# A change to a kernel

A Trainium2 kernel in raw Bass. Each change is traced through the code before it is run; then its result is given, and at the end why.

## The inputs

From the reference program:

~~~python
D_MODEL = 1024
BATCH = 1
SEQ = 512
DEPTH = 2
GRID_W = 64
CTX_LEN = 256
N_MIXERS = 2
N_ATTN_LAYERS = (DEPTH + 1) // 2
N_GLA_LAYERS = DEPTH // 2
ALPHA = (2.0 * DEPTH) ** 0.25
BETA = (8.0 * DEPTH) ** -0.25
LN_EPS = 1e-5
DIFF_HEADS = 8
DIFF_HEAD_DIM = D_MODEL // DIFF_HEADS // 2
Q_BLOCK = 128
ROPE_BASE = 10000.0
ROT_FREQS = DIFF_HEAD_DIM // 4
GLA_HEADS = 4
GLA_DK = D_MODEL // 2 // GLA_HEADS
GLA_DV = D_MODEL // GLA_HEADS
GLA_GATE_RANK = 16
GLA_TAU = 16.0
GLA_CHUNK = 64
N_EXPERTS = 16
N_GROUPS = 4
EXPERTS_PER_GROUP = N_EXPERTS // N_GROUPS
TOP_K = 2
D_EXPERT = D_MODEL // 2
MOE_BLOCK = 128
kernel_name = 'hybrid_diffattn_gla_grouped_moe_prefix'
_drawn_inputs = setup_inputs
def setup_inputs(seed: int = 0) -> dict:
    key = jax.random.key(seed)
    ks = jax.random.split(key, 24)
    def nrm(k, shape, scale):
        return jax.random.normal(k, shape, jnp.float32) * scale
    dk_tot = GLA_HEADS * GLA_DK
    dv_tot = GLA_HEADS * GLA_DV
    return {
        'x': nrm(ks[0], (BATCH, SEQ, D_MODEL), 1.0),
        'c': nrm(ks[1], (BATCH, D_MODEL), 1.0),
        'ctx': nrm(ks[2], (BATCH, CTX_LEN, D_MODEL), 1.0),
        'c_ctx': nrm(ks[3], (D_MODEL,), 1.0),
        'ada_w': nrm(ks[4], (DEPTH, D_MODEL, 6 * D_MODEL), D_MODEL ** -0.5),
        'ada_b': nrm(ks[5], (DEPTH, 6 * D_MODEL), 0.02),
        'ln_g': 1.0 + nrm(ks[6], (DEPTH, 2, D_MODEL), 0.02),
        'ln_b': nrm(ks[7], (DEPTH, 2, D_MODEL), 0.02),
        'attn_w_qkv': nrm(ks[8], (N_ATTN_LAYERS, D_MODEL, 3 * D_MODEL), D_MODEL ** -0.5),
        'attn_w_o': nrm(ks[9], (N_ATTN_LAYERS, D_MODEL, D_MODEL), BETA * D_MODEL ** -0.5),
        'attn_lambda': nrm(ks[10], (N_ATTN_LAYERS, 4, DIFF_HEAD_DIM), 0.1),
        'attn_subln_g': 1.0 + nrm(ks[11], (N_ATTN_LAYERS, 2 * DIFF_HEAD_DIM), 0.02),
        'gla_w_in': nrm(ks[12], (N_GLA_LAYERS, D_MODEL, 2 * dk_tot + 2 * dv_tot), D_MODEL ** -0.5),
        'gla_wg_down': nrm(ks[13], (N_GLA_LAYERS, 2, D_MODEL, GLA_GATE_RANK), D_MODEL ** -0.5),
        'gla_wg_up': nrm(ks[14], (N_GLA_LAYERS, 2, GLA_GATE_RANK, dk_tot), GLA_GATE_RANK ** -0.5),
        'gla_bg': nrm(ks[15], (N_GLA_LAYERS, 2, dk_tot), 0.1),
        'gla_norm_g': 1.0 + nrm(ks[16], (N_GLA_LAYERS, GLA_DV), 0.02),
        'gla_w_o': nrm(ks[17], (N_GLA_LAYERS, dv_tot, D_MODEL), BETA * dv_tot ** -0.5),
        'router_w': nrm(ks[18], (D_MODEL, N_EXPERTS), D_MODEL ** -0.5),
        'router_b': nrm(ks[19], (N_EXPERTS,), 0.01),
        'moe_w_gate': nrm(ks[20], (DEPTH, N_EXPERTS, D_MODEL, D_EXPERT), D_MODEL ** -0.5),
        'moe_w_up': nrm(ks[21], (DEPTH, N_EXPERTS, D_MODEL, D_EXPERT), D_MODEL ** -0.5),
        'moe_w_down': nrm(ks[22], (DEPTH, N_EXPERTS, D_EXPERT, D_MODEL), BETA * D_EXPERT ** -0.5),
    }
def setup_inputs(seed=0):
    import zlib
    import numpy as np
    out = dict(_drawn_inputs(seed))
    spreads = {}
    factors = {'attn_subln_g': 4.037, 'gla_bg': 2.956, 'gla_norm_g': 5.367}
    for name, (base, spread) in spreads.items():
        noise = np.random.default_rng([zlib.crc32(name.encode()), seed]).standard_normal(out[name].shape)
        drawn = base * np.exp(spread * noise) if base else spread * noise
        out[name] = jnp.asarray(drawn.astype(out[name].dtype))
    for name, factor in factors.items():
        out[name] = (out[name] * factor).astype(out[name].dtype)
    return out
~~~

## The kernel

This version passes the check below. Parts that the changes do not touch are left out, as marked.

~~~python
from contextlib import ExitStack
import math
import numpy as np
import concourse.bass as bass
from concourse import mybir
ALU = mybir.AluOpType
ACT = mybir.ActivationFunctionType
F32 = mybir.dt.float32
I32 = mybir.dt.int32
AX = mybir.AxisListType
P = 128
D = 1024
KC = D // P
SEQ, CTX = 512, 256
TOK = SEQ + CTX
LT, CT = SEQ // P, CTX // P
NT = LT + CT
ALPHA = 4.0 ** 0.25
EPS = 1e-5
HEADS, HD = 8, 64
# ... lines 21 to 29 left out
TILES = [NT, LT]
HB = P // 2
NTHR = TOK // HB
POS = NE // 2
RANK_AT = [0, 2, 5, 6, 9, 10, 13, 14, 1, 15, 12, 11, 8, 7, 4, 3]
MAXP = [31, 23]
PADB = MAXP[0] + 3
ROWC = 128
STREAM = [("ada", 0, j) for j in range(4)]
# ... lines 39 to 45 left out
GLA0 = len(STREAM)
# ... lines 47 to 76 left out
LAYER0_COUNTS = {
# ... lines 78 to 89 left out
    "y_all": 1,
    "scat": 192,
# ... lines 92 to 104 stand in the diff
    "lgk": 64,
    "ya_ld0": 64,
# ... lines 107 to 109 left out
def after(l, name, v):
    return v + (LAYER0_COUNTS[name] if l else 0)
def constants():
    ident = np.eye(P, dtype=np.float32)
# ... lines 114 to 129 left out
    cs = np.stack([np.cos(ang), np.sin(ang)], 1).astype(np.float32).reshape(P, 2 * SEQ)
# ... lines 131 to 135 left out
    row = np.zeros((P, ROWC), np.float32)
# ... lines 137 to 144 left out
def build(nc, a, out, consts, dumps=None):
    dumps = dumps or {}
    stack = ExitStack()
    with stack:
        def sb(name, cols, dt=F32, parts=P):
            return stack.enter_context(nc.sbuf_tensor(name, [parts, cols], dt))
        def sem(name):
            return stack.enter_context(nc.semaphore(name))
        def dram(name, shape, dt=F32):
            return nc.dram_tensor(name, shape, dt, kind="Internal").ap()
        ring = sb("ring", RING * SLOT)
        A0, A1, A2, A3 = (sb(f"arena{i}", NT * D) for i in range(4))
# ... lines 157 to 163 stand in the diff
        rowc = cst[:, 4 * P:4 * P + ROWC]
        thr, key0, rank_at, half0, jrow = (rowc[:, 0:NTHR], rowc[:, 12:28], rowc[:, 28:44], rowc[:, 44:60],
                                           rowc[:, 60:60 + MAXP[0]])
        modd = dram("mod_rows", [2, 2, 6 * D])
        pad = dram("expert_rows", [PADB * P, D])
        xsave = dram("x_between_layers", [SEQ, D])
        cur = [0]
        def take(n):
            cur[0] += n
            return sm[:, cur[0] - n:cur[0]]
        c_raw, c_act = take(16), take(16)
        modc = [take(32) for _ in range(2)]
# ... lines 176 to 179 left out
        bst, mv, sd, nmu = take(12), take(2), take(2), take(2)
        W2 = take(12)
# ... lines 182 to 187 stand in the diff
        tabI = idx32[:, 12:135]
        peI, ldI, finI = tabI[:, 0:62], tabI[:, 62:118], tabI[:, 118:123]
# ... lines 190 to 199 left out
        modc_ld = sem("mod_cols_loaded")
        xt_mm = sem("x_transposed")
        ht_l = sem("h_latent_ready")
        ht_c = sem("h_context_ready")
        S = {}
        for n in ("proj_mm", "qraw", "rot_mm", "rope_cos", "rope_done", "ctx_ev", "v_mm", "v_ev",
                  "sc_mm", "sc_half", "maxed", "exped", "pmix", "at_mm", "at_ev_lo", "at_ev_hi", "o_mm", "o_ev",
                  "lam_ld", "lam_a", "lam_b", "rms_sqrt", "dve", "act", "pool",
                  "cs_ld", "xres_ld", "routerw_ld",
# ... lines 209 to 222 stand in the diff
        X = [A2[:, :].rearrange("p (t n) -> p t n", t=NT), A1[:, :].rearrange("p (t n) -> p t n", t=NT)]
        qT = A2[:, 0:4 * TOK].rearrange("p (h t) -> p h t", h=4)
        kT = A2[:, 4 * TOK:8 * TOK].rearrange("p (h t) -> p h t", h=4)
        vA = A3[:, 0:NT * 512].rearrange("p (t n) -> p t n", t=NT)
        PR = [A3[:, NT * 512 + i * 2 * TOK:NT * 512 + (i + 1) * 2 * TOK].rearrange("p (m k) -> p m k", m=2) for i in range(2)]
# ... lines 228 to 233 left out
        ADAT = [[A3[:, 1024:1536]], [half1[:, 0, :], half1[:, 1, :]], [A0[:, 4096 + i * 512:4608 + i * 512] for i in range(3)]]
        ADAB = [[A3[:, 1536:2048]], [half1[:, 2, :], half1[:, 3, :]], [A0[:, 2048 + i * 512:2560 + i * 512] for i in range(3)]]
# ... lines 236 to 242 stand in the diff
        RT = A0[:, 2048:4096]
        xrow = A0[:, 0:D]
        xT = A0[:, D:2 * D].rearrange("p (c t) -> p c t", c=KC)
        gsil, gate = A0[:, 2 * D:2 * D + FE], A0[:, 2 * D + FE:3 * D]
        gT = A0[:, 3 * D:3 * D + FE].rearrange("p (c t) -> p c t", c=4)
        ysb = A0[:, 4 * D:5 * D]
# ... lines 249 to 255 stand in the diff
        R1 = A2[:, 0:LT * D].rearrange("p (t n) -> p t n", t=LT)
        QK = A3[:, 0:4096].rearrange("p (h k t) -> p h k t", h=GH, k=2)
        KX = A3[:, 4096:5120].rearrange("p (h t) -> p h t", h=GH)
# ... lines 259 to 262 left out
        LS = W0[:, 1536:3072].rearrange("p (d t) -> p d t", d=2)
# ... lines 264 to 266 left out
        VARO = A0[:, 1536:2048].rearrange("p (k t) -> p k t", k=4)
        VARD = [A0[:, 2048 + 768 * i:2816 + 768 * i].rearrange("p (k t) -> p k t", k=6) for i in range(2)]
        KXG = A0[:, 3584:4096].rearrange("p (d t) -> p d t", d=2)
# ... lines 270 to 275 left out
        def bcast_row(ap_1d, n):
            return ap_1d.unsqueeze(0).to_broadcast([P, n])
# ... lines 278 to 297 left out
        def expert_stream(eng, l, stream, passed):
            with eng.Fori(1, POS) as m:
                o = 28 * stream - 4
                e = eng.value_load(ldI[0:1, bass.ds(4 * m + o, 1)], min_val=2, max_val=NE - 1)
                for i, done in enumerate(("u_mm", "g_mm", "yd_mm")):
                    r = eng.value_load(ldI[0:1, bass.ds(4 * m + o + 1 + i, 1)], min_val=1, max_val=2 * MAXP[l])
                    eng.wait_ge(L[l][done], r)
                    eng.sem_inc(passed, 1)
                    expert_load(eng, l, i, e, stream)
# ... lines 307 to 325 left out
        def _(sp):
# ... lines 327 to 339 left out
            def store_rows(ph):
                sp.wait_ge(ada_row, (4, 12, 24)[ph])
                for i, tile in enumerate(ADAT[ph]):
                    for q in range(4):
                        l, js, ps = rows_of(ph, i, q)
                        dst = modd[l].rearrange("s (j q n) -> q s j n", q=4, n=P)[q, :, js, :]
                        sp.dma_start(dst, tile[ps, :].rearrange("p (j n) -> p j n", j=4)).then_inc(ada_st[ph], 16)
            def free(p):
                q = before(p)
                kind, l, j = STREAM[q]
                if kind == "moe":
# ... lines 351 to 357 stand in the diff
                    sp.wait_ge(L[1]["rows2_ld"], after(1, "rows2_ld", 48))
                elif kind == "wo":
                    last = turns(l).index(("o", TILES[l] - 1))
                    sp.wait_ge(L[l]["turn_use"], after(l, "turn_use", last + 1))
                else:
                    sp.wait_ge(ring_used, used_value(q))
            def issue(p):
                if p >= RING:
                    free(p)
# ... lines 367 to 372 stand in the diff
                src = a["x"][0][t * P:(t + 1) * P, :] if t < LT else a["ctx"][0][(t - LT) * P:(t - LT + 1) * P, :]
                sp.dma_start(xst[:, t, :], src).then_inc(x_ld, 16)
# ... lines 375 to 394 left out
            for i in (0, 1, 2):
                free(MOE0 + i)
                expert_load(sp, 0, i, 0, 0)
            store_rows(2)
# ... lines 399 to 418 stand in the diff
        def _(pe):
# ... lines 420 to 422 left out
            def ada(n, dst):
# ... lines 424 to 426 left out
                for c in range(KC):
                    for q in range(4):
# ... lines 429 to 445 stand in the diff
            pe.wait_ge(silu_c, 1)
            for n in range(4):
                if n >= 2:
# ... lines 449 to 455 stand in the diff
            for hg in range(2):
                base = 4 + 3 * hg
                if hg:
                    pe.wait_ge(S["o_ev"], NT * 4 * hg)
# ... lines 460 to 617 left out
            def moe(l):
# ... lines 619 to 630 left out
                pe.sem_inc(E["yd_mm"], 1)
# ... lines 632 to 636 left out
                with pe.Fori(0, MAXP[l]) as j:
                    with pe.If(j + 1 < nb):
# ... lines 639 to 674 left out
                        mm.then_inc(E["yd_mm"], 1)
            pe.wait_ge(S["o_ev"], 48)
            pe.wait_ge(ada_row, 24)
# ... lines 678 to 687 stand in the diff
                if h == 0:
# ... lines 689 to 691 left out
                    pe.wait_ge(S["gq_ev"], i - 1)
# ... lines 693 to 699 stand in the diff
                        mm = pe.matmul(bank[2 + i % 2][:, 0:CTX], w[:, c, h * P:(h + 1) * P], hT[:, c, SEQ:TOK],
                                       start=(c == 0), stop=(c == KC - 1))
                    mm.then_inc(S["gk_mm"], 1)
                if h == 3:
                    pe.wait_ge(S["gq_mm"], i + 1)
# ... lines 705 to 712 stand in the diff
            for c in range(KC):
                mm = pe.matmul(bank[1][0:64, 0:CTX], wdn[:, c, :], hT[:, c, SEQ:TOK], start=(c == 0), stop=(c == KC - 1))
# ... lines 715 to 826 left out
            for t in range(LT):
                outputs(GH - 1, t)
# ... lines 829 to 834 stand in the diff
            def link(ins):
                cnt[0] += 1
                ins.then_inc(S["act"], 1)
                act.wait_ge(S["act"], cnt[0])
# ... lines 839 to 848 stand in the diff
            act.activation(lam4[:, 2:4], lam4[:, 0:2], ACT.Exp).then_inc(S["lam_b"], 1)
            context_h(0)
            for hg in range(2):
                if hg:
                    act.wait_ge(S["o_mm"], NT * 4 * hg)
                    act.wait_ge(ada_st[1], 128)
                for i in range(8 * hg, 8 * hg + 8):
                    hb, dst = i % 4, (qT, kT)[(i % 8) // 4]
# ... lines 857 to 866 left out
                scale = float(HD) ** -0.5
# ... lines 868 to 946 left out
            def moe(l):
                E = L[l]
                act.wait_ge(E["tbl"], 1)
                nb = act.value_load(finI[0:1, 2:3], min_val=9, max_val=MAXP[l] + 1)
                def turned(j):
# ... lines 952 to 959 stand in the diff
                turned(0)
                act.dma_start(xrow, pad[P:2 * P, :]).then_inc(E["gath"], 16)
                with act.Fori(0, MAXP[l]) as j:
                    with act.If(j + 1 < nb):
                        for h in range(2):
                            act.wait_ge(E["g_mm"], 2 * j + h + 1)
                            act.activation(gsil[:, h * 256:(h + 1) * 256], gbank[h], ACT.Silu).then_inc(E["silu"], 1)
                        turned(j + 1)
# ... lines 968 to 1006 stand in the diff
            act.wait_ge(S["gd_mm"], 1)
            act.activation(gdT[0:64, 0:SEQ], bank[0][0:64, :], ACT.Copy)
            act.activation(gdT[0:64, SEQ:TOK], bank[1][0:64, 0:CTX], ACT.Copy).then_inc(S["gd_ev"], 1)
# ... lines 1010 to 1016 stand in the diff
                act.activation(dst, bank[6 + n % 2][:, :], ACT.Copy if j < 4 else ACT.Silu).then_inc(S["gv_ev"], 1)
# ... lines 1018 to 1033 left out
            bias = lambda n: bstot[:, n:n + 1]
# ... lines 1035 to 1118 left out
        def _(v):
            cnt = [0]
            def link(ins):
                cnt[0] += 1
                ins.then_inc(S["dve"], 1)
                v.wait_ge(S["dve"], cnt[0])
            def ada(n, src):
# ... lines 1126 to 1128 left out
                cols = slice((m % 4) * P, (m % 4 + 1) * P)
                if m == 0:
                    v.wait_ge(adab_ld[ph], 64 * len(ADAB[ph]))
# ... lines 1132 to 1141 stand in the diff
            v.memset(ADAB[0][0], 0.0).then_inc(S["init"], 1)
            for n in range(4):
# ... lines 1144 to 1148 left out
            for i in range(2):
                ins = v.tensor_tensor_reduce(out=Z[:, i * HD:(i + 1) * HD], in0=lv4[:, 2 * i, :], in1=lv4[:, 2 * i + 1, :], scale=1.0, scalar=0.0,
# ... lines 1151 to 1157 left out
            for hg in range(2):
                for i in range(8 * hg, 8 * hg + 8):
                    hb, dst = i % 4, (qT, kT)[(i % 8) // 4]
# ... lines 1161 to 1224 left out
            def rms_rows(l):
# ... lines 1226 to 1232 left out
                for t in range(n):
# ... lines 1234 to 1236 left out
                    g = normg[l].unsqueeze(1).to_broadcast([P, nh, w])
                    if t == 0:
# ... lines 1239 to 1246 stand in the diff
                link(v.reciprocal(sd[:, col:col + 1], sd[:, col:col + 1]))
                v.scalar_tensor_tensor(nmu[:, col:col + 1], mv[:, 0:1], -1.0, sd[:, col:col + 1], ALU.mult, ALU.mult
                                       ).then_inc(L[l][name_r], 1)
            def mixer_norm(l):
                for t in range(TILES[l]):
# ... lines 1252 to 1254 left out
                    v.wait_ge(L[l]["rows2_ld"], after(l, "rows2_ld", 48 if t < LT else 64))
                    for h in range(2):
                        ins = v.tensor_tensor(Z[:, h * 512:(h + 1) * 512], bank[4 * (t % 2) + h][:, :], gm[:, h * 512:(h + 1) * 512], ALU.mult)
                    ins.then_inc(L[l]["z_done"], 1)
# ... lines 1259 to 1265 stand in the diff
                m = n * 16
                Mv, PM, aff = RT[:, 0:m], RT[:, 96:112 + m], RT[:, 208:208 + m]
# ... lines 1268 to 1310 left out
            def route_2(l):
# ... lines 1312 to 1370 left out
                for s in range(2):
                    ins = v.tensor_reduce(pet[:, :, s], bj[:, s], AX.X, ALU.add)
# ... lines 1373 to 1380 left out
            def moe(l):
# ... lines 1382 to 1384 left out
                def turned(j):
                    v.wait_ge(E["xt"], j + 1)
# ... lines 1387 to 1392 stand in the diff
                        for h in range(2):
                            v.wait_ge(E["silu"], 2 * j + h + 1)
                            cols = slice(h * 256, (h + 1) * 256)
                            v.tensor_tensor(gate[:, cols], bank[3][:, cols], gsil[:, cols], ALU.mult).then_inc(E["gmul"], 1)
                        for h in range(2):
                            v.wait_ge(E["gt_mm"], 2 * j + h + 1)
                            v.tensor_copy(gT[:, 2 * h:2 * h + 2, :], gtbank[h].rearrange("p (c t) -> p c t", c=2)).then_inc(E["gt_ev"], 1)
# ... lines 1400 to 1425 stand in the diff
                v.wait_ge(S["ls_exp"], h + 1)
                bg = bgc[:, 4 * d + h:4 * d + h + 1]
# ... lines 1428 to 1430 left out
                for o, w in [(b * P, P) for b in range(4)] + [(SEQ, CTX)]:
                    src, dst = LS[:, d, o:o + w], gb[:, d, o:o + w]
                    if d:
                        src, dst = src[:, ::-1], dst[:, ::-1]
                    one = ones[:, 0:1].to_broadcast([P, w])
                    ins = v.tensor_tensor_scan(dst, one, src, 0.0, ALU.mult, ALU.add)
# ... lines 1437 to 1520 left out
            mixer_norm(1)
# ... lines 1522 to 1527 stand in the diff
            def link(ins):
                cnt[0] += 1
                ins.then_inc(S["pool"], 1)
                g.wait_ge(S["pool"], cnt[0])
# ... lines 1532 to 1534 left out
            for i in range(16):
                hb, dst = i % 4, (qT, kT)[(i % 8) // 4]
# ... lines 1537 to 1539 left out
                g.tensor_tensor(dst[:, hb, 0:SEQ], qraw[i % 2], cosT, ALU.mult).then_inc(S["rope_cos"], 1)
                if i % 8 == 7:
                    l = i // 8
# ... lines 1543 to 1549 stand in the diff
                w = (P, DV)[l]
                gsrc = (a["attn_subln_g"][0], a["gla_norm_g"][0])[l]
                g.dma_start(normg[l], gsrc.unsqueeze(0).to_broadcast([P, w])).then_inc(L[l]["rows_ld"], 16)
                g.dma_start(rwt, a["router_w"].rearrange("(p c) e -> p c e", c=KC)).then_inc(S["routerw_ld"], 16)
            def mixer_rows(l):
# ... lines 1555 to 1592 left out
                g.wait_ge(E["turn_use"], after(l, "turn_use", turns(l).index(("o", TILES[l] - 1)) + 1))
                for i in (1, 2):
                    expert_load(g, l, i, 1, 1)
            def dispatch(l):
# ... lines 1597 to 1604 stand in the diff
            def gate_weights():
                link(g.memset(wdn, 0.0))
                g.sem_inc(S["wz"], 1)
                for d in range(2):
# ... lines 1609 to 1656 stand in the diff
            dispatch(0)
# ... lines 1658 to 1705 left out
~~~

## The check

Each version is built for the chip and then run in the instruction-level simulator with its race detector on. The run must end, and the outputs must be finite and agree with the reference within bounds. A version can fail by a data race, a semaphore race, a deadlock, NaN or inf, wrong values, a read of memory that it has not written, or a refusal by the build. The simulator fills memory that was never written with NaN and refuses most reads of bytes that still belong to an earlier tile. The race detector takes semaphore waits and drains, with what follows from them, as order. Queue order serves between TensorE's matmuls and transposes, except in the row-tile case below; on another engine it does not order a compute instruction's write after an earlier compute instruction's read, whatever the distance. It also counts as data races, when nothing orders them, two engines on one PSUM bank and 32-partition quadrant, reads included; two matmuls from different row tiles of one tiling mode into one bank and quadrant; and two Pool instructions in which different Q7 cores both read or both write the same 16 partitions, the cores being counted from each operand's start partition. A wait on an engine's compute instruction covers its earlier compute instructions. Most reads of SBUF or PSUM bytes last written under another tensor's name are refused, padding included.

## Change 1, to the kernel above

~~~diff
--- before.py
+++ after.py
@@ -92,13 +92,14 @@
     "mask": 1,
     "rank_mm": 1,
     "dest": 1,
-    "xfin": 6,
+    "xfin": 4,
+    "diag": 1,
+    "pd_mm": 6,
     "z2_done": 6,
     "bn2": 6,
     "ln2_sqrt": 6,
     "ln2_r": 6,
     "ln2_n": 6,
-    "ya_scaled": 6,
     "rows_ld": 16,
     "rows2_ld": 64,
     "rows3_ld": 64,
@@ -157,7 +158,7 @@
         cst = sb("cst", 4 * P + ROWC)
         cs = sb("cos_sin_or_masks", 8 * P)
         U = sb("union_small", 1792)
-        sm = sb("small", 372)
+        sm = sb("small", 388)
         idx32 = sb("idx32", 140, I32)
         bank = [stack.enter_context(nc.psum_tensor(f"bank{i}", [P, 512], F32)) for i in range(8)]
         ident, rot, tri, ones = (cst[:, i * P:(i + 1) * P] for i in range(4))
@@ -182,6 +183,7 @@
         bgc = take(8)
         epst = take(1)
         rb = take(16)
+        lnc = take(16)
         bstot, etot = take(24), take(12)
         ctot = [8, 22]
         destI = idx32[:, 0:12]
@@ -209,14 +211,14 @@
                   "gq_mm", "gq_ev", "gk_mm", "gk_ev", "gv_mm", "gv_ev", "gd_mm", "gd_ev",
                   "gw_ld", "gu_mm", "ls_exp", "ls_done", "lv_arg", "lv_exp", "lv_mul", "lv_mm", "lv_ev",
                   "tl_exp", "tl_done", "kc_exp", "kc_done", "kc_mm", "kc_ev", "st_mm", "st_ev", "off_mm", "off_ev", "go_mm", "go_ev",
-                  "gss", "wz", "router_b_ld", "passed", "bg_ld", "xsave_st", "mask_ld", "init", "outst", "sp_passed"):
+                  "gss", "wz", "router_b_ld", "passed", "xsave_st", "mask_ld", "lnc_ld", "t2_mm", "h2", "init", "outst", "yfill"):
             S[n] = sem(n)
         L = [{n: sem(n) for n in LAYER0_COUNTS}]
         L.append(dict(L[0]))
         for l in range(2):
             L[l].update({n: sem(f"{n}{l}") for n in (
                 "tbl", "gath",
-                "xt", "xt_a", "xt_v", "g_mm", "u_mm", "silu", "gmul", "gt_mm", "gt_ev", "yd_mm", "y_a", "y_v", "y_st", "yfill")})
+                "xt", "xt_a", "xt_v", "g_mm", "u_mm", "silu", "gmul", "gt_mm", "gt_ev", "yd_mm", "y_a", "y_v", "y_st")})
         block = stack.enter_context(nc.Block())
         hT = A0[:, :].rearrange("p (c t) -> p c t", c=KC)
         xst = A1[:, :].rearrange("p (t n) -> p t n", t=NT)
@@ -236,7 +238,8 @@
         oT = [A0[:, i * D:(i + 1) * D].rearrange("p (c t) -> p c t", c=KC) for i in range(2)]
         HF = [[A1[:, t * D:(t + 1) * D] for t in range(NT)], [A2[:, t * D:(t + 1) * D] for t in range(LT)]]
         htmp = A0[:, 2 * D:3 * D]
-        gmc = A0[:, 5 * D:6 * D]
+        gmc = A3[:, 3 * D:4 * D]
+        lng2, lnb2 = A1[:, 0:D], A1[:, D:2 * D]
         scf, shf = A0[:, 4 * D:5 * D], A0[:, 5 * D:6 * D]
         gm, lng, lnb, Z = (A3[:, i * D:(i + 1) * D] for i in range(4))
         lamv = A3[:, 0:4 * HD]
@@ -249,7 +252,9 @@
         gbank = [bank[2][:, 0:256], bank[7][:, 0:256]]
         gtbank = [bank[4][:, 0:256], bank[2][:, 256:512]]
         YB = [A1, A2]
-        yab = [[YB[l][:, (2 * i + k) * D:(2 * i + k + 1) * D] for i in range(3) for k in range(2)] for l in range(2)]
+        yab = [[YB[l][:, i * D:(i + 1) * D] for i in range(6)] for l in range(2)]
+        yab[1] += [A0[:, 0:D], A0[:, D:2 * D]]
+        DIAG = [A3[:, 4 * D + k * P:4 * D + (k + 1) * P] for k in range(2 * NT + 1)]
         normg = [U[:, 256:256 + P], U[:, 256:256 + DV]]
         rwt = U[:, 0:128].rearrange("p (c n) -> p c n", c=KC)
         V1 = A1[:, :].rearrange("p (t n) -> p t n", t=NT)
@@ -351,7 +356,7 @@
                     i = j % 3
                     v = sp.value_load(finI[0:1, (0, 1, 2)[i]:(1, 2, 3)[i]], min_val=8, max_val=2 * MAXP[l] + 2)
                     sp.wait_ge(L[l][("u_mm", "g_mm", "yd_mm")[i]], v)
-                    sp.sem_inc(S["sp_passed"], 1)
+                    sp.sem_inc(S["passed"], 1)
                 elif kind == "gap":
                     sp.wait_ge(S["go_mm"], 16)
                     sp.wait_ge(S["xres_ld"], 16 * (NT + LT))
@@ -367,6 +372,8 @@
                 sp.dma_start(slot(p), src_of(p) if STREAM[p][0] != "moe" else None).then_inc(ring_ld[SLOT_OF[p]], 16)
             for p in range(4):
                 issue(p)
+            for k, name in enumerate(("ln_g", "ln_b")):
+                sp.dma_start(lnc[:, k * KC:(k + 1) * KC], a[name][0, 1].rearrange("(p c) -> p c", c=KC)).then_inc(S["lnc_ld"], 16)
             sp.wait_ge(S["init"], 2)
             load_bias(0)
             for t in range(NT):
@@ -399,20 +406,19 @@
             mod_cols(sp, 1, 2)
             for l in range(2):
                 for p in range(GLA0, MOEBASE[1] if l else GLA0):
-                    if p == GLA0 + 3:
-                        sp.wait_ge(L[0]["z2_done"], NT)
+                    if p == GLA0 + 2:
+                        sp.wait_ge(L[0]["pd_mm"], NT)
                     if STREAM[p][0] != "gap":
                         issue(p)
                     if p == GLA0:
                         sp.wait_ge(S["rope_done"], 16)
-                        for m in range(2):
-                            sp.wait_ge(L[m]["yfill"], 16)
+                        sp.wait_ge(S["yfill"], 32)
                         sp.dma_start(cs[:, :], consts[:, 4 * P + ROWC + 2 * SEQ:NCONST]).then_inc(S["mask_ld"], 16)
                 for i in range(3 if l else 0):
                     free(MOEBASE[l] + i)
                     expert_load(sp, l, i, 0, 0)
                 sp.wait_ge(L[l]["tbl"], 1)
-                expert_stream(sp, l, 0, S["sp_passed"])
+                expert_stream(sp, l, 0, S["passed"])
             for q in range(len(STREAM) - RING, len(STREAM)):
                 sp.wait_ge(ring_ld[SLOT_OF[q]], 16 * loads(q))
         @block.tensor
@@ -429,17 +435,38 @@
                         mm = pe.matmul(dst[32 * q:32 * q + 2, :], cw[:, c, :], w[:, c, q * P:(q + 1) * P],
                                        start=(c == 0), stop=(c == KC - 1))
                 mm.then_inc(ring_used, 1)
-            def transpose_x(l):
-                nl = X[0] if l else xst
+            def transpose_x():
                 for c in range(KC):
                     if c >= 3:
-                        pe.wait_ge(ht_l, KC * l + c - 2)
-                        pe.wait_ge(ht_c, KC * l + c - 2)
+                        pe.wait_ge(ht_l, c - 2)
+                        pe.wait_ge(ht_c, c - 2)
                     for t in range(NT):
                         b = bank[c % 3] if t < LT else bank[3 + c % 3]
                         o = (t % LT) * P
-                        mm = pe.transpose(b[:, o:o + P], nl[:, t, :].rearrange("p (q c) -> p c q", c=KC)[:, c, :], ident)
+                        mm = pe.transpose(b[:, o:o + P], xst[:, t, :].rearrange("p (q c) -> p c q", c=KC)[:, c, :], ident)
                     mm.then_inc(xt_mm, 1)
+            def fetched(l, t):
+                pe.wait_ge(L[l][f"ya_ld{t % 3}"], after(l, f"ya_ld{t % 3}", 32 * (t // 3 + 1)))
+            def weigh(t):
+                fetched(0, t)
+                if t == 0:
+                    pe.wait_ge(L[0]["diag"], 1)
+                if t >= 2:
+                    pe.wait_ge(L[0]["z2_done"], t - 1)
+                for h in range(2):
+                    for k in range(2):
+                        mm = pe.matmul(bank[4 + 2 * (t % 2) + h][:, :], DIAG[k * NT + t], yab[0][2 * (t % 3) + k][:, h * 512:(h + 1) * 512],
+                                       start=(k == 0), stop=(k == 1))
+                mm.then_inc(L[0]["pd_mm"], 1)
+            def turn_x(t):
+                pe.wait_ge(L[0]["ln2_n"], t + 1)
+                if t >= 2:
+                    pe.wait_ge(S["h2"], t - 1 if t < LT else t)
+                b = bank[0:2] if t in (0, 2) else bank[2:4]
+                for c in range(KC):
+                    mm = pe.transpose(b[c // 4][:, (c % 4) * P:(c % 4 + 1) * P],
+                                      X[0][:, t, :].rearrange("p (q c) -> p c q", c=KC)[:, c, :], ident)
+                mm.then_inc(S["t2_mm"], 1)
             pe.wait_ge(const_ld, 48)
             for i in range(2):
                 pe.transpose(bank[6 + i][:, 0:P], ident, ident)
@@ -449,7 +476,7 @@
                     pe.wait_ge(ada_row, n - 1)
                 ada(n, bank[6 + n % 2][:, 0:P])
             pe.wait_ge(x_ld, 16 * NT)
-            transpose_x(0)
+            transpose_x()
             pe.wait_ge(ht_l, KC)
             pe.wait_ge(ht_c, KC)
             k_blk = 0
@@ -678,10 +705,12 @@
             mixer_out(0)
             ranks(0)
             moe(0)
-            pe.wait_ge(L[0]["xfin"], NT)
-            transpose_x(1)
-            pe.wait_ge(ht_l, 2 * KC)
-            pe.wait_ge(ht_c, 2 * KC)
+            weigh(0)
+            weigh(1)
+            for t in range(LT):
+                weigh(t + 2)
+                turn_x(t)
+            pe.wait_ge(S["h2"], LT)
             for i in range(8):
                 part, h = divmod(i, 4)
                 p = GLA0 + part
@@ -693,7 +722,11 @@
                 for c in range(KC):
                     mm = pe.matmul(bank[i % 2][:, :], w[:, c, h * P:(h + 1) * P], hT[:, c, 0:SEQ], start=(c == 0), stop=(c == KC - 1))
                 mm.then_inc(S["gq_mm"], 1)
+                if i < CT:
+                    turn_x(LT + i)
                 if part:
+                    if h == 0:
+                        pe.wait_ge(S["h2"], NT)
                     if h >= 2:
                         pe.wait_ge(S["gk_ev"], h - 1)
                     for c in range(KC):
@@ -705,8 +738,8 @@
                     if part:
                         pe.wait_ge(S["gk_mm"], 4)
                     pe.sem_inc(ring_used, 1)
-            pe.wait_ge(S["gw_ld"], 64)
-            pe.wait_ge(S["wz"], 2)
+            pe.wait_ge(S["gw_ld"], 96)
+            pe.wait_ge(S["wz"], 1)
             pe.wait_ge(S["gq_ev"], 8)
             for c in range(KC):
                 pe.matmul(bank[0][0:64, :], wdn[:, c, :], hT[:, c, 0:SEQ], start=(c == 0), stop=(c == KC - 1))
@@ -829,6 +862,19 @@
             mixer_out(1)
             ranks(1)
             moe(1)
+            pe.wait_ge(L[1]["y_all"], after(1, "y_all", 1))
+            pe.wait_ge(L[1]["diag"], after(1, "diag", 1))
+            for t in range(LT):
+                for h in range(2):
+                    pe.matmul(bank[2 * t + h][:, :], DIAG[2 * LT], X[1][:, t, h * 512:(h + 1) * 512], start=True, stop=False,
+                              skip_group_check=True)
+            for t in range(LT):
+                fetched(1, t)
+                for h in range(2):
+                    for k in range(2):
+                        mm = pe.matmul(bank[2 * t + h][:, :], DIAG[k * LT + t], yab[1][2 * t + k][:, h * 512:(h + 1) * 512],
+                                       start=False, stop=(k == 1), skip_group_check=True)
+                mm.then_inc(L[1]["pd_mm"], 1)
         @block.scalar
         def _(act):
             cnt = [0]
@@ -839,10 +885,10 @@
             act.wait_ge(const_ld, 48)
             act.activation(c_act, c_raw, ACT.Silu).then_inc(silu_c, 1)
             def context_h(l):
-                act.wait_ge(modc_ld, 16 * 2 * (l + 1))
+                act.wait_ge(modc_ld, 16 * 2)
                 mvv = modc[l].rearrange("p (v s c) -> p v s c", v=2, s=2)
                 for c in range(KC):
-                    act.wait_ge(xt_mm, KC * l + c + 1)
+                    act.wait_ge(xt_mm, c + 1)
                     act.activation(hT[:, c, SEQ:TOK], bank[3 + c % 3][:, 0:CTX], ACT.Identity,
                                    bias=mvv[:, 0, 1, c:c + 1], scale=mvv[:, 1, 1, c:c + 1]).then_inc(ht_c, 1)
             act.wait_ge(S["lam_a"], 1)
@@ -952,8 +998,7 @@
                     act.wait_ge(E["xt"], j + 1)
                     act.activation(xT[:, 4:8, :], bank[1][:, :].rearrange("p (c t) -> p c t", c=4), ACT.Copy).then_inc(E["xt_a"], 1)
                 act.sem_inc(E["y_a"], 1)
-                for m in range(2):
-                    act.wait_ge(L[m]["yfill"], 16)
+                act.wait_ge(S["yfill"], 32)
                 act.dma_start(pad[(PADB - 1) * P:, :], X[l][:, 0, :]).then_inc(E["y_st"], 16)
                 act.wait_ge(E["scat"], after(l, "scat", 32 * TILES[l]))
                 act.dma_start(xrow, pad[0:P, :]).then_inc(E["gath"], 16)
@@ -968,39 +1013,58 @@
                         act.dma_start(xrow, pad[bass.ds(j * P + 2 * P, P), :]).then_inc(E["gath"], 16)
                         act.wait_ge(E["yd_mm"], j + 2)
                         act.wait_ge(E["y_st"], 16 * (j + 1))
-                        act.activation(ysb[:, 0:512], bank[5][:, :], ACT.Copy).then_inc(E["y_a"], 1)
+                        if l == 0:
+                            act.activation(ysb[:, 0:512], bank[5][:, :], ACT.Copy).then_inc(E["y_a"], 1)
                         act.wait_ge(E["y_a"], j + 2)
                         act.wait_ge(E["y_v"], j + 2)
                         act.dma_start(pad[bass.ds(j * P, P), :], ysb).then_inc(E["y_st"], 16)
                 stores = act.value_load(finI[0:1, 3:4], min_val=16, max_val=16 * PADB)
                 act.wait_ge(E["y_st"], stores)
                 act.sem_inc(E["y_all"], 1)
-                n = TILES[l]
-                def scale(t):
-                    ya = yab[l][2 * (t % 3)]
-                    name = f"ya_ld{t % 3}"
-                    act.wait_ge(E[name], after(l, name, 32 * (t // 3 + 1)))
-                    act.activation(ya, ya, ACT.Copy, scale=W2[:, t:t + 1]).then_inc(E["ya_scaled"], 1)
-                scale(0)
-                scale(1)
-                for t in range(n):
+                def normal(t):
                     act.wait_ge(E["bn2"], after(l, "bn2", t + 1))
                     if t:
                         act.wait_ge(E["ln2_n"], after(l, "ln2_n", t))
                     act.activation(sd[:, 1:2], mv[:, 1:2], ACT.Sqrt, bias=epst).then_inc(E["ln2_sqrt"], 1)
                     act.wait_ge(E["ln2_r"], after(l, "ln2_r", t + 1))
-                    x = X[l][:, t, :]
-                    act.activation(x, x, ACT.Identity, bias=nmu[:, 1:2], scale=sd[:, 1:2]).then_inc(E["ln2_n"], 1)
-                    if t + 2 < n:
-                        scale(t + 2)
+                    if l == 0:
+                        x = X[0][:, t, :]
+                        act.activation(x, x, ACT.Identity, bias=nmu[:, 1:2], scale=sd[:, 1:2]).then_inc(E["ln2_n"], 1)
+                    else:
+                        for h in range(2):
+                            b = bank[2 * t + h][:, :]
+                            ins = act.activation(b, b, ACT.Identity, bias=nmu[:, 1:2], scale=sd[:, 1:2])
+                        ins.then_inc(E["ln2_n"], 1)
+                if l == 0:
+                    for t in range(NT):
+                        normal(t)
+                        if 1 <= t < LT:
+                            modulated(t - 1)
+                        if t == LT - 1:
+                            modulated(t)
+                else:
+                    for t in range(LT):
+                        normal(t)
+            def modulated(t):
+                s = 0 if t < LT else 1
+                mvv = modc[1].rearrange("p (v s c) -> p v s c", v=2, s=2)
+                if t == 0:
+                    act.wait_ge(S["lnc_ld"], 33)
+                act.wait_ge(S["t2_mm"], t + 1)
+                b = bank[0:2] if t in (0, 2) else bank[2:4]
+                for c in range(KC):
+                    ins = act.activation(hT[:, c, t * P:(t + 1) * P], b[c // 4][:, (c % 4) * P:(c % 4 + 1) * P], ACT.Identity,
+                                         bias=mvv[:, 0, s, c:c + 1], scale=mvv[:, 1, s, c:c + 1])
+                ins.then_inc(S["h2"], 1)
             mixer_out(0)
             moe(0)
-            context_h(1)
             for i in range(8):
                 part, h = divmod(i, 4)
                 act.wait_ge(S["gq_mm"], i + 1)
                 act.activation(QK[:, h, part, :], bank[i % 2][:, :], ACT.Copy, scale=(DK ** -0.5 if part == 0 else 1.0)
                                ).then_inc(S["gq_ev"], 1)
+                if i < CT:
+                    modulated(LT + i)
                 if part:
                     act.wait_ge(S["gk_mm"], h + 1)
                     act.activation(KX[:, h, :], bank[2 + i % 2][:, 0:CTX], ACT.Copy).then_inc(S["gk_ev"], 1)
@@ -1010,7 +1074,7 @@
             inv = 1.0 / TAU
             def project(n):
                 j, t = vr_tiles[n]
-                if j == 4 and t == 0:
+                if n == 0:
                     act.wait_ge(S["xsave_st"], 16 * LT)
                 act.wait_ge(S["gv_mm"], n + 1)
                 dst = (V1 if j < 4 else R1)[:, t, (j % 2) * 512:(j % 2 + 1) * 512]
@@ -1132,10 +1196,10 @@
                 one = 1.0 if j in (2, 3, 8, 9) else 0.0
                 v.scalar_tensor_tensor(ADAT[ph][m // 4][:, cols], src, one, ADAB[ph][m // 4][:, cols], ALU.add, ALU.add).then_inc(ada_row, 1)
             def latent_h(l):
-                v.wait_ge(modc_ld, 16 * 2 * (l + 1))
+                v.wait_ge(modc_ld, 16 * 2)
                 mvv = modc[l].rearrange("p (v s c) -> p v s c", v=2, s=2)
                 for c in range(KC):
-                    v.wait_ge(xt_mm, KC * l + c + 1)
+                    v.wait_ge(xt_mm, c + 1)
                     v.tensor_scalar(hT[:, c, 0:SEQ], bank[c % 3][:, :], mvv[:, 1, 0, c:c + 1], mvv[:, 0, 0, c:c + 1],
                                     ALU.mult, ALU.add).then_inc(ht_l, 1)
             v.memset(epst, EPS).then_inc(S["init"], 1)
@@ -1239,8 +1303,8 @@
                         v.wait_ge(L[l]["rows_ld"], after(l, "rows_ld", 16))
                     v.tensor_tensor(o, o, g, ALU.mult).then_inc(L[l]["on_rdy"], 1)
             def stats(l, t, x, name_bn, name_sqrt, name_r, col):
-                link(v.bn_stats(bst[:, 0:6], x[:, 0:512]))
-                link(v.bn_stats(bst[:, 6:12], x[:, 512:1024]))
+                link(v.bn_stats(bst[:, 0:6], x[0]))
+                link(v.bn_stats(bst[:, 6:12], x[1]))
                 v.bn_aggr(mv, bst.rearrange("p (k s) -> p k s", k=2)).then_inc(L[l][name_bn], 1)
                 v.wait_ge(L[l][name_bn], after(l, name_bn, t + 1))
                 v.wait_ge(L[l][name_sqrt], after(l, name_sqrt, t + 1))
@@ -1259,7 +1323,7 @@
                     v.wait_ge(L[l]["z_done"], after(l, "z_done", t + 1))
                     x = X[l][:, t, :]
                     link(v.scalar_tensor_tensor(x, x, ALPHA, Z, ALU.mult, ALU.add))
-                    stats(l, t, x, "bn", "ln_sqrt", "ln_r", 0)
+                    stats(l, t, (x[:, 0:512], x[:, 512:1024]), "bn", "ln_sqrt", "ln_r", 0)
             def route(l):
                 n = TILES[l]
                 E = L[l]
@@ -1387,6 +1451,24 @@
                     v.tensor_copy(xT[:, 0:4, :], bank[0][:, :].rearrange("p (c t) -> p c t", c=4)).then_inc(E["xt_v"], 1)
                 v.sem_inc(E["y_v"], 1)
                 turned(0)
+                n = TILES[l]
+                for k in range(2 * n):
+                    ins = v.tensor_scalar(DIAG[k], ident, W2[:, k:k + 1], None, ALU.mult)
+                if l:
+                    ins = v.tensor_scalar(DIAG[2 * n], ident, ALPHA, None, ALU.mult)
+                ins.then_inc(E["diag"], 1)
+                if l == 0:
+                    v.wait_ge(S["lnc_ld"], 32)
+                    v.wait_ge(modc_ld, 64)
+                    sh, sc = (modc[1][:, k * 16:(k + 1) * 16].rearrange("p (s c) -> p s c", s=2) for k in range(2))
+                    g, b = (lnc[:, k * KC:(k + 1) * KC].unsqueeze(1).to_broadcast([P, 2, KC]) for k in range(2))
+                    fold = bstot[:, 0:16].rearrange("p (s c) -> p s c", s=2)
+                    link(v.tensor_tensor(fold, sc, b, ALU.mult))
+                    link(v.tensor_tensor(sh, sh, fold, ALU.add))
+                    link(v.tensor_tensor(sc, sc, g, ALU.mult))
+                    v.sem_inc(S["lnc_ld"], 1)
+                else:
+                    v.wait_ge(E["rows3_ld"], after(l, "rows3_ld", 48))
                 with v.Fori(0, MAXP[l]) as j:
                     with v.If(j + 1 < nb):
                         v.wait_ge(E["u_mm"], j + 1)
@@ -1400,26 +1482,45 @@
                         turned(j + 1)
                         v.wait_ge(E["yd_mm"], j + 2)
                         v.wait_ge(E["y_st"], 16 * (j + 1))
-                        v.tensor_copy(ysb[:, 512:1024], bank[6][:, :]).then_inc(E["y_v"], 1)
-                n = TILES[l]
-                for t in range(n):
-                    x = X[l][:, t, :]
-                    ya, yb = yab[l][2 * (t % 3)], yab[l][2 * (t % 3) + 1]
-                    v.wait_ge(E["ya_scaled"], after(l, "ya_scaled", t + 1))
+                        if l == 0:
+                            v.tensor_copy(ysb[:, 512:1024], bank[6][:, :]).then_inc(E["y_v"], 1)
+                        else:
+                            v.tensor_tensor(ysb[:, 0:512], bank[5][:, :], gm[:, 0:512], ALU.mult).then_inc(E["y_a"], 1)
+                            v.tensor_tensor(ysb[:, 512:1024], bank[6][:, :], gm[:, 512:1024], ALU.mult).then_inc(E["y_v"], 1)
+            def combine_0():
+                E = L[0]
+                for t in range(NT):
+                    x, z, gr = X[0][:, t, :], yab[0][2 * (t % 3)], gm if t < LT else gmc
+                    v.wait_ge(E["pd_mm"], t + 1)
                     if t == 0:
-                        v.wait_ge(E["rows3_ld"], after(l, "rows3_ld", 64 if l == 0 else 48))
-                    link(v.scalar_tensor_tensor(ya, yb, W2[:, n + t:n + t + 1], ya, ALU.mult, ALU.add))
-                    v.tensor_tensor(ya, ya, gm if t < LT else gmc, ALU.mult).then_inc(E["z2_done"], 1)
-                    v.wait_ge(E["z2_done"], after(l, "z2_done", t + 1))
-                    link(v.scalar_tensor_tensor(x, x, ALPHA, ya, ALU.mult, ALU.add))
-                    stats(l, t, x, "bn2", "ln2_sqrt", "ln2_r", 1)
+                        v.wait_ge(E["rows3_ld"], 32)
+                    for h in range(2):
+                        cols = slice(h * 512, (h + 1) * 512)
+                        ins = v.tensor_tensor(z[:, cols], bank[4 + 2 * (t % 2) + h][:, :], gr[:, cols], ALU.mult)
+                    ins.then_inc(E["z2_done"], 1)
+                    v.wait_ge(E["z2_done"], t + 1)
+                    link(v.scalar_tensor_tensor(x, x, ALPHA, z, ALU.mult, ALU.add))
+                    stats(0, t, (x[:, 0:512], x[:, 512:1024]), "bn2", "ln2_sqrt", "ln2_r", 1)
+            def combine_1():
+                E = L[1]
+                def scaled(t):
+                    v.wait_ge(E["ln2_n"], after(1, "ln2_n", t + 1))
+                    for h in range(2):
+                        cols = slice(h * 512, (h + 1) * 512)
+                        ins = v.tensor_tensor(X[1][:, t, cols], bank[2 * t + h][:, :], lng[:, cols], ALU.mult)
+                    ins.then_inc(E["z2_done"], 1)
+                for t in range(LT):
+                    v.wait_ge(E["pd_mm"], after(1, "pd_mm", t + 1))
+                    stats(1, t, (bank[2 * t][:, :], bank[2 * t + 1][:, :]), "bn2", "ln2_sqrt", "ln2_r", 1)
+                    if t:
+                        scaled(t - 1)
+                scaled(LT - 1)
             rms_rows(0)
             mixer_norm(0)
             route(0)
             route_2(0)
             moe(0)
-            latent_h(1)
-            v.wait_ge(ht_l, 2 * KC)
+            combine_0()
             v.wait_ge(S["mask_ld"], 16)
             def log_sigmoid(h, d):
                 gb = GB[h % 2]
@@ -1522,6 +1623,7 @@
             route(1)
             route_2(1)
             moe(1)
+            combine_1()
         @block.gpsimd
         def _(g):
             cnt = [0]
@@ -1543,7 +1645,7 @@
                     g.wait_ge(S["v_mm"], NT * (l + 1))
                     w = slice(l * PADB // 2 * P, (l + 1) * PADB // 2 * P)
                     g.dma_start(pad[w, :].rearrange("(b p) n -> p b n", p=P),
-                                cs[:, :].unsqueeze(1).to_broadcast([P, PADB // 2, D])).then_inc(L[l]["yfill"], 16)
+                                cs[:, :].unsqueeze(1).to_broadcast([P, PADB // 2, D])).then_inc(S["yfill"], 16)
             def row(l, s, vec):
                 return bcast_row(modd[l][s, vec * D:(vec + 1) * D], D)
             def small_rows(l):
@@ -1597,8 +1699,7 @@
                 E = L[l]
                 n = TILES[l]
                 g.wait_ge(E["dest"], after(l, "dest", 1))
-                for m in range(2):
-                    g.wait_ge(L[m]["yfill"], 16)
+                g.wait_ge(S["yfill"], 32)
                 for k in range(2 * n):
                     g.indirect_dma_start(out=pad, out_offset=bass.IndirectOffsetOnAxis(ap=destI[:, k:k + 1], axis=0),
                                          in_=HF[l][k % n], in_offset=None).then_inc(E["scat"], 16)
@@ -1609,48 +1710,60 @@
                     g.dma_start(wdn[:, :, 32 * d:32 * d + RANK], a["gla_wg_down"][0, d].rearrange("(p c) r -> p c r", c=KC)).then_inc(S["gw_ld"], 16)
                     g.dma_start(wup[32 * d:32 * d + RANK, :], a["gla_wg_up"][0, d]).then_inc(S["gw_ld"], 16)
                 for d in range(2):
-                    g.dma_start(bgc[:, 4 * d:4 * d + 4], a["gla_bg"][0, d].rearrange("(h p) -> p h", p=P), allow_slow_non_contiguous=True).then_inc(S["bg_ld"], 16)
-                g.wait_ge(S["bg_ld"], 32)
-                g.sem_inc(S["wz"], 1)
+                    g.dma_start(bgc[:, 4 * d:4 * d + 4], a["gla_bg"][0, d].rearrange("(h p) -> p h", p=P), allow_slow_non_contiguous=True).then_inc(S["gw_ld"], 16)
             def moe(l):
                 E = L[l]
                 n = TILES[l]
                 g.wait_ge(E["tbl"], 1)
+                def passed():
+                    g.sem_inc(S["passed"], 1)
+                def final_rows(*dst):
+                    for to, name in zip(dst, ("ln_g", "ln_b")):
+                        g.dma_start(to, bcast_row(a[name][l, 1], D)).then_inc(E["rows3_ld"], 16)
+                g.dma_start(gm, row(l, 0, 5)).then_inc(E["rows3_ld"], 16)
+                if l == 0:
+                    g.dma_start(gmc, row(l, 1, 5)).then_inc(E["rows3_ld"], 16)
+                else:
+                    final_rows(lng, lnb)
                 if l == 0:
                     gate_weights()
                 expert_stream(g, l, 1, S["passed"])
                 last = g.value_load(finI[0:1, 4:5], min_val=16, max_val=16 * PADB)
                 g.wait_ge(E["gath"], last)
-                g.sem_inc(S["passed"], 1)
-                g.dma_start(gm, row(l, 0, 5)).then_inc(E["rows3_ld"], 16)
-                if l == 0:
-                    g.dma_start(gmc, row(l, 1, 5)).then_inc(E["rows3_ld"], 16)
-                g.dma_start(lng, bcast_row(a["ln_g"][l, 1], D)).then_inc(E["rows3_ld"], 16)
-                g.dma_start(lnb, bcast_row(a["ln_b"][l, 1], D)).then_inc(E["rows3_ld"], 16)
-                g.wait_ge(E["y_all"], after(l, "y_all", 1))
+                passed()
+                stored = g.value_load(finI[0:1, 3:4], min_val=16, max_val=16 * PADB)
+                g.wait_ge(E["y_st"], stored)
+                passed()
                 def fetch(t):
+                    i = 2 * (t if l else t % 3)
                     for k in range(2):
-                        g.indirect_dma_start(out=yab[l][2 * (t % 3) + k], out_offset=None, in_=pad,
+                        g.indirect_dma_start(out=yab[l][i + k], out_offset=None, in_=pad,
                                              in_offset=bass.IndirectOffsetOnAxis(ap=destI[:, k * n + t:k * n + t + 1], axis=0)
                                              ).then_inc(E[f"ya_ld{t % 3}"], 16)
-                fetch(0)
-                fetch(1)
-                fetch(2)
-                for t in range(n):
-                    x = X[l][:, t, :]
-                    if t + 3 < n:
-                        g.wait_ge(E["bn2"], after(l, "bn2", t + 1))
-                        fetch(t + 3)
-                    g.wait_ge(E["ln2_n"], after(l, "ln2_n", t + 1))
-                    if t == 0:
-                        g.wait_ge(E["rows3_ld"], after(l, "rows3_ld", 64 if l == 0 else 48))
-                    link(g.tensor_tensor(x, x, lng, ALU.mult))
-                    g.tensor_tensor(x, x, lnb, ALU.add).then_inc(E["xfin"], 1)
-                    g.wait_ge(E["xfin"], after(l, "xfin", t + 1))
-                    if l:
+                for t in range(LT - (l == 0)):
+                    fetch(t)
+                if l == 0:
+                    for t in range(3, NT):
+                        g.wait_ge(E["bn2"], t - 2)
+                        fetch(t)
+                    g.wait_ge(E["bn2"], LT)
+                    final_rows(lng2, lnb2)
+                    g.wait_ge(E["bn2"], NT)
+                    g.wait_ge(E["rows3_ld"], 64)
+                    for t in range(LT):
+                        x = X[0][:, t, :]
+                        g.wait_ge(S["t2_mm"], t + 1)
+                        link(g.tensor_tensor(x, x, lng2, ALU.mult))
+                        g.tensor_tensor(x, x, lnb2, ALU.add).then_inc(E["xfin"], 1)
+                        g.wait_ge(E["xfin"], t + 1)
+                        g.dma_start(xsave[t * P:(t + 1) * P, :], x).then_inc(S["xsave_st"], 16)
+                else:
+                    for t in range(LT):
+                        x = X[1][:, t, :]
+                        g.wait_ge(E["z2_done"], after(l, "z2_done", t + 1))
+                        g.tensor_tensor(x, x, lnb, ALU.add).then_inc(E["xfin"], 1)
+                        g.wait_ge(E["xfin"], after(l, "xfin", t + 1))
                         g.dma_start(out[0][t * P:(t + 1) * P, :], x).then_inc(S["outst"], 16)
-                    elif t < LT:
-                        g.dma_start(xsave[t * P:(t + 1) * P, :], x).then_inc(S["xsave_st"], 16)
             g.wait_ge(S["o_mm"], 48)
             g.wait_ge(S["o_ev"], 48)
             mixer_rows(0)
~~~

### Trace

1. The hunks in diff order.
- Counts: `xfin` 4, `diag` 1 and `pd_mm` 6 appear; `ya_scaled` goes.
- `sm` grows 372 to 388 for `lnc = take(16)`.
- Semaphores: `sp_passed`, `bg_ld` and the per-layer `yfill` go; `lnc_ld`, `t2_mm`, `h2` and one `yfill` come.
- Buffers: `gmc` to A3[3D:4D], `lng2`/`lnb2` in A1[0:2D], `yab[1]` gains A0[0:2D], `DIAG` from A3[4D].
- SP: `lnc` loads, waits on `pd_mm` and `yfill` 32.
- PE: `weigh` (banks 4-7), `turn_x` (banks 0-3), and a final combine in all eight banks.
- ACT: `normal`, `modulated`, and no ysb copy in layer 1. `project` waits on `xsave_st` at n == 0.
- DVE: DIAG, modulation fold, gm-scaled ysb in layer 1, `combine_0`, `combine_1`.
- Pool: gate rows early, `gw_ld` to 96, new fetch loops.

2. Space and counts. `take(16)` matches 388-372. The largest DIAG index is 12, ending at 4096+13*128 = 5760 of 6144. `gw_ld` receives 2*2+2 = 6 DMAs, which is the 96 waited for. `wz` is 1 after the linked memset. `yfill` gets two DMAs and every waiter asks for 32, so no partial count is used.

3. Does the fold use the right values in order? `v.wait_ge(S["lnc_ld"], 32)` takes both loads and `modc_ld` 64 takes all columns. Three linked ops give sh + sc*b, then sc*g. The increment to 33 follows the last link, and ACT waits for 33. Only that chain can reach 33, so it closes.

4. Can layer 0 stall? `weigh(0)` and `weigh(1)` need only fetches and `diag`. `weigh(2)` needs `z2_done` 1, and `turn_x(0)` needs `ln2_n` 1. ACT runs normal(0), normal(1), modulated(0), normal(2), modulated(1), normal(3), modulated(2), modulated(3). `turn_x(2)` asks for `h2` 1 and `turn_x(3)` for 2, both reachable. The last, `turn_x(5)`, asks for `h2` 5, which modulated(4) gives after `gq_mm` 1. There is no cycle.

5. Banks in layer 0. Tiles 0 and 2 take banks 0,1; tiles 1, 3, 4 and 5 take 2,3. `turn_x(4)` waits for `h2` 4 and `turn_x(5)` for 5, so each earlier read of 2,3 has ended. The q projection at i = 0 uses bank 0 after `pe.wait_ge(S["h2"], LT)`. The first gk matmul, in bank 2, comes after `h2` NT. `weigh(2)` reuses 4,5 after `z2_done` 1.

6. A1 in layer 0. `fetch(3)` rewrites yab 0 and 1 after `bn2` 1, hence after z of tile 0 was read. `lng2`/`lnb2` land there after `bn2` 4, hence after tile 3's read. V1 overwrites them only after `xsave_st` 64, which follows the last Pool ops. These accesses are ordered.

7. `rows3_ld` in layer 0: DVE waits for 32 while only gm and gmc are outstanding. The other two are issued after `bn2` 4, which DVE produces after that wait. In layer 1 the wait is 64+48, the full total. No ambiguity.

8. Layer 0 fetch semaphores. Tile t uses `ya_ld{t % 3}`. Tiles 0 and 3 share `ya_ld0`, but `g.wait_ge(E["bn2"], t - 2)` at t = 3 needs `bn2` 1. That follows `pd_mm` 1, which follows PE's wait for 32. The second pair's increments cannot meet the first wait.

9. Does layer 1 keep that ordering? There `for t in range(LT - (l == 0))` runs t = 0, 1, 2, 3 with no wait between trips. Separate destinations come from `i = 2 * (t if l else t % 3)`, but the semaphore is still `ya_ld{t % 3}`. Trips 0 and 3 put four DMAs on `ya_ld0`: two for yab[1][0:2] and two for yab[1][6:8]. Layer 0 left the count at 64, so it climbs to 128.

10. The consumer is `fetched(1, 0)`, which waits for 64+32*(0+1) = 96. The four DMAs post up to 64 increments, and any 32 of them meet the wait. Can anything hold fetch(3) back until PE has passed 96? Pool's earlier waits on `gath` and `y_st` precede all four fetches. The `z2_done` waits come after them. Nothing ties fetch(3) to PE.

11. Could queue order save it? The Trainium skill's DMA page states that a DMA's 16 increments come from engines finishing independently. It says two in-flight DMAs sharing one semaphore can satisfy the earlier wait before its data has landed, and asks for one semaphore per in-flight slot. Sharing the Pool queue therefore does not close this. PE may read yab[1][0] or [1] with `ya_ld0` at 96 made partly of fetch(3)'s increments. The wait for tile 3, 64+64 = 128, takes the full total and is sound; tiles 1 and 2 have own semaphores.

12. A partial count also stands in passing code: `rows2_ld` 48 of 64. The lines issuing those rows are left out, so whether the fourth load is held back cannot be settled.

13. The final combine's banks. PE writes bank 1 after `y_all`. In layer 1 ACT's last engine instruction in the expert loop is the copy of bank 1 into xT, with `xt_a`. The ACT ysb copy that used to follow it, and whose `y_a` wait covered it, is gone. `act.sem_inc(E["y_all"], 1)` is sequencer work and, by the skill's PSUM page, no completion signal. A PE wait for that last `xt_a` would close both bank 1 and fetch(3)'s write into xT. PE's loop body is left out, so this stays a possible data race.

14. The rest of `combine_1`. The ALPHA matmul opens each bank with start=True and four start=False matmuls per tile add to it. Stats read one PSUM source at a time. ACT normalises in place after `ln2_r`, DVE scales after `ln2_n`, and Pool touches only SBUF. Since ysb already carries gm, the algebra agrees.

15. Weighing. The shared `ya_ld0` is visible in printed lines and exists on every schedule: the 96 wait can be met by increments of either tile's fetches. The bank 1 and xT suspicion rests on unseen lines. The forecast is a semaphore race on `ya_ld0` in layer 1, with an unordered read of yab[1][0:2] as its consequence. The remaining doubt is whether same-queue gathers are taken as ordered.

Verdict before the run: it fails with a semaphore race (chance of passing: 13 in 100).

### Result

The version failed with a data race.

~~~text
RaceCondition: Single-core race (core 0)
WRITE(arena0) without proper synchronization with prior op WRITE(arena0) which is Activation instruction #823, but this WRITE is only synchronized with Activation instructions through #822. The current op is SDMA packets on SWDGE queue 0 (qPoolDynamic) engines 0,1,2,3,4,5,6,7,8,9,10,11,12,13,14,15 (#135 on engine 0).
Prior Instruction I-5843 : ACT Activation wait:S[xt1]>=R[Activation_tmp_5840] out=[dt.float32@arena0_set+1536:[[6144, 128], [1, 512]]] in=[dt.float32@bank1_set:[[512, 128], [1, 512]], 0, 1, 0] func=ActivationFunctionType.Copy  update:S[xt_a1]++1
Current Instruction I-8898 :  PL DMACopy out=[dt.float32@arena0_set+1024:[[6144, 128], [1, 1024]]] in=[dt.float32@expert_rows_set:[[1024, 4352], [1, 1024]], dt.int32@idx32_set+7:[[140, 128], [1, 1]], R[Pool_last_index_8896]] queue=qPoolDynamic mode=Copy oob_is_err=True cce_op=AluOpType.bypass single_packet=False ant_dge_precooked=False  update:S[ya_ld0]+=16
~~~

## Trying a fix

Step 13: I-5843 is ACT's last `turned` copy, bank 1 to xT, in layer 1 (`xt1`, `xt_a1`); I-8898 is fetch(3)'s k=1 gather (`idx32_set+7`) into A0[D:2D]. ACT must await `xt_a` before its y_st store. Steps 9 and 10's `ya_ld0` overlap is mended too.

~~~diff
--- before.py
+++ after.py
@@ -1016,4 +1016,6 @@
                         if l == 0:
                             act.activation(ysb[:, 0:512], bank[5][:, :], ACT.Copy).then_inc(E["y_a"], 1)
+                        else:
+                            act.wait_ge(E["xt_a"], j + 2)
                         act.wait_ge(E["y_a"], j + 2)
                         act.wait_ge(E["y_v"], j + 2)
@@ -1742,4 +1744,6 @@
                                              ).then_inc(E[f"ya_ld{t % 3}"], 16)
                 for t in range(LT - (l == 0)):
+                    if t == 3:
+                        g.wait_ge(E["ya_ld0"], after(l, "ya_ld0", 32))
                     fetch(t)
                 if l == 0:
~~~

`turned(j + 1)` brings `xt_a` to j + 2, so the new wait cannot stall. Each y_st store, and hence Pool's fetches and `y_all`, then follows the copy, which also frees bank 1 for PE. Pool reaches `ya_ld0` 96 from fetch(0) alone, so fetch(3) adds its increments after those that PE counts. No buffer or semaphore is added. The risk left is a fault in the final combine, which had not yet run. Chance of passing: 84 in 100.

The patched version passed the check.

The pass confirms the two hunks together; neither was tested alone, and the patched version was not run on a chip. The patch cures the fault, giving up fetch(3)'s overlap with the landing of fetch(0), which a semaphore of its own would keep. "ACT must await `xt_a`" is too strong: DVE could await it before its `y_v`. "Had not yet run" is unproven: the ALPHA matmuls need only `y_all` and `diag`. "Each y_st store" holds for the stores in the loop; the filler store from `X[l][:, 0, :]` is issued before it. That the new wait cannot stall also rests on `xt` reaching j + 2 in PE's left-out loop body; the pass bears it out for the run shown.

## Why change 1 failed

The deciding rule comes from the check and the message: semaphore coverage, not issue order. The Trainium skill's PSUM page agrees that a sequencer's passing an instruction is not its completion, so the hazard is real. Before the change no layer 1 fetch wrote A0, and ACT's own ysb copy with the `y_a` wait ahead of the store ordered the xT copy before the store. The change both removed that cover and put `yab[1][7]` on xT; DVE's ysb ops still cover its half. Store latency probably hides the race on a chip (not run).

The trace in hindsight. Step 15 ranked the shared `ya_ld0` above the real fault, which step 13 had found. Step 13 then assumed "A PE wait for that last `xt_a` would close both". For a wait after the loop that is false: Pool reaches `fetch` through `gath` and `y_st`, without PE. ACT's final store waited only for `yd_mm`, earlier `y_st`, `y_a` and `y_v`, and the last trip's `turned(j + 1)` had already prepared one tile more. Setting `yab[1]` beside `xT = A0[:, D:2 * D]` and following that wait chain showed the race.

A race on the count needs fetch(3)'s increments, and the overlapping write is reported on fetch(3) itself. The shared `ya_ld0` is a plausible second fault, reported by neither run; the patched version makes Pool wait for fetch(0) first. The bank 1 gap, also unreported, is closed by ACT's new wait, since `y_all` follows it. Step 14's count is loose: two start=False matmuls per bank, four per tile.

To carry over. When an engine's last compute instruction in a loop is moved to another engine, list what its completion wait covered implicitly, and check every later conflicting access to those buffers, especially operands prepared one trip ahead.
